# A change to a kernel

A Trainium2 kernel in raw Bass. Each change is traced through the code before it is run; then its result is given, and at the end why.

## The inputs

From the reference program:

~~~python
D_MODEL = 1024
BATCH = 1
SEQ = 256
DEPTH = 2
CHUNK = 64
N_A_LAYERS = max(1, DEPTH // 2)
N_B_LAYERS = DEPTH - N_A_LAYERS
N_HEADS = 16
HEAD_DIM = D_MODEL // N_HEADS
Q_BLOCK = 128
CONV_K = 31
N_EXPERTS = 16
N_GROUPS = 4
EXPERTS_PER_GROUP = N_EXPERTS // N_GROUPS
TOP_K = 2
D_EXPERT = D_MODEL
MOE_BLOCK = 256
ALPHA = (2.0 * DEPTH) ** 0.25
BETA = (8.0 * DEPTH) ** -0.25
LN_EPS = 1e-5
kernel_name = "yoco_conformer_fox_grouped_moe_deepnorm"
_drawn_inputs = setup_inputs
def setup_inputs(seed: int = 0) -> dict:
    key = jax.random.key(seed)
    ks = jax.random.split(key, 32)
    D, H, F, E = D_MODEL, N_HEADS, D_EXPERT, N_EXPERTS
    f32 = jnp.float32
    def nrm(i, shape, scale):
        return jax.random.normal(ks[i], shape, f32) * scale
    w_kvf = jnp.concatenate([
        nrm(20, (D, D), D ** -0.5),
        nrm(21, (D, D), BETA * D ** -0.5),
        nrm(22, (D, H), 0.1 * D ** -0.5)], axis=1)
    return {
        "x": nrm(0, (BATCH, SEQ, D), 1.0),
        "c": nrm(1, (BATCH, D), 1.0),
        "w_ada": nrm(2, (DEPTH, D, 6 * D), 0.1 * D ** -0.5),
        "b_ada": nrm(3, (DEPTH, 6 * D), 0.01),
        "ln_mix_g": 1.0 + nrm(4, (DEPTH, D), 0.02),
        "ln_mix_b": nrm(5, (DEPTH, D), 0.02),
        "ln_ffn_g": 1.0 + nrm(6, (DEPTH, D), 0.02),
        "ln_ffn_b": nrm(7, (DEPTH, D), 0.02),
        "w_pw1": nrm(8, (N_A_LAYERS, D, 2 * D), D ** -0.5),
        "b_pw1": nrm(9, (N_A_LAYERS, 2 * D), 0.01),
        "w_dw": nrm(10, (N_A_LAYERS, CONV_K, 1, D), CONV_K ** -0.5),
        "b_dw": nrm(11, (N_A_LAYERS, D), 0.01),
        "conv_ln_g": 1.0 + nrm(12, (N_A_LAYERS, D), 0.02),
        "conv_ln_b": nrm(13, (N_A_LAYERS, D), 0.02),
        "w_pw2": nrm(14, (N_A_LAYERS, D, D), BETA * D ** -0.5),
        "b_pw2": nrm(15, (N_A_LAYERS, D), 0.01),
        "w_ada_kv": nrm(16, (D, 2 * D), 0.1 * D ** -0.5),
        "b_ada_kv": nrm(17, (2 * D,), 0.01),
        "w_kvf": w_kvf,
        "b_f": 1.0 + 4.0 * jax.random.uniform(ks[23], (H,), f32),
        "w_q": nrm(24, (N_B_LAYERS, D, D), D ** -0.5),
        "w_o": nrm(25, (N_B_LAYERS, D, D), BETA * D ** -0.5),
        "router_w": nrm(26, (D, E), D ** -0.5),
        "router_b": nrm(27, (E,), 0.01),
        "w_gate": nrm(28, (DEPTH, E, D, F), D ** -0.5),
        "w_up": nrm(29, (DEPTH, E, D, F), D ** -0.5),
        "w_down": nrm(30, (DEPTH, E, F, D), BETA * F ** -0.5),
    }
def setup_inputs(seed=0):
    import zlib
    import numpy as np
    out = dict(_drawn_inputs(seed))
    spreads = {}
    factors = {'b_pw1': 3.617, 'conv_ln_g': 3.615, 'b_ada_kv': 4.046}
    for name, (base, spread) in spreads.items():
        noise = np.random.default_rng([zlib.crc32(name.encode()), seed]).standard_normal(out[name].shape)
        drawn = base * np.exp(spread * noise) if base else spread * noise
        out[name] = __import__('jax').numpy.asarray(drawn.astype(out[name].dtype))
    for name, factor in factors.items():
        out[name] = (out[name] * factor).astype(out[name].dtype)
    return out
~~~

## The kernel

This version passes the check below. Parts that the changes do not touch are left out, as marked.

~~~python
import collections
import math
from contextlib import ExitStack
import concourse.bass as bass
from concourse import mybir
F32 = mybir.dt.float32
I32 = mybir.dt.int32
ALU = mybir.AluOpType
ACT = mybir.ActivationFunctionType
AX = mybir.AxisListType
P = 128
BANK = 512
SLOTS = 32
STRIPS = 4
MOST_BLOCKS = 32
RING = 8
MASKED = -1e30
LN_EPS = 1e-5
def trunk_kernel(nc, x, c, w_ada, b_ada, ln_mix_g, ln_mix_b, ln_ffn_g, ln_ffn_b,
                 w_pw1, b_pw1, w_dw, b_dw, conv_ln_g, conv_ln_b, w_pw2, b_pw2,
                 w_ada_kv, b_ada_kv, w_kvf, b_f, w_q, w_o,
                 router_w, router_b, w_gate, w_up, w_down, out):
    DEPTH, E, D, F = w_gate.shape
    SEQ = x.shape[1]
    TAPS = w_dw.shape[1]
    HEADS = b_f.shape[0]
    HD = D // HEADS
    GROUPS, PER = 4, 4
    TT = SEQ // P
    KD = D // P
    KH = KD // 2
    HALF = D // 2
    PAD = TAPS - 1
    ALPHA = (2.0 * DEPTH) ** 0.25
    assert (D, F, TT, HD, E, DEPTH) == (1024, 1024, 2, 64, GROUPS * PER, 2)
    QUART = D // STRIPS
    NC = QUART // P
    assert HALF == BANK and SLOTS * STRIPS == P
    ROW_BA, ROW_BB, ROW_BDW, ROW_LNG, ROW_LNB = range(TAPS, TAPS + 5)
    NROWS = TAPS + 5
    FOURS = (TAPS + 3) // 4
    SHIFTED = SEQ + 4 * (FOURS - 1)
    ADA_G = 4
# ... lines 44 to 48 left out
    L_ADAKV = L_PW2 + 2
# ... lines 50 to 52 left out
    L_WK = L_ADA1_G1 + ADA_G
    L_WV = L_WK + 2
    L_WQ = L_WV + 2
    L_ADA1_G2 = L_WQ + 2
    L_WO = L_ADA1_G2 + ADA_G
    L_MOE1 = L_WO + 2
    LOADS = L_MOE1 + 6 * E
    EXTRA = 1
    home, earlier, visit, opens = [], [], [], {}
# ... lines 62 to 73 left out
        earlier.append(None if i in opens else last_in.get(s))
# ... lines 75 to 77 left out
    def frees(index):
        experts = sum(min(max(index + 1 - first, 0), 6 * E) for first in (L_MOE0, L_MOE1))
        of_expert = any(first <= index < first + 6 * E for first in (L_MOE0, L_MOE1))
        return of_expert, experts if of_expert else index + 1 - experts
    def halves(w):
        return w.rearrange("(h k p) f -> h p k f", h=2, p=P)
    def long_halves(w):
        return w.rearrange("(h p k) f -> h p k f", h=2, p=P)
# ... lines 86 to 98 left out
    ctx = ExitStack()
    with ctx:
        def sb(name, shape, dt=F32):
            return ctx.enter_context(nc.sbuf_tensor(name, shape, dt))
        def sem(name):
            return ctx.enter_context(nc.semaphore(name))
        def slot(index):
            return ring[:, home[index], :] if home[index] < RING else spare
# ... lines 107 to 122 left out
        before = sb("before", [P, P])
# ... lines 124 to 148 left out
        r_s = sb("r_s", [P, TT])
        r_n = sb("r_n", [P, E])
        r_start = sb("r_start", [P, E])
        r_all = sb("r_all", [P, 1])
        place = [sb(f"place{i}", [P, TT]) for i in range(2)]
        share = [sb(f"share{i}", [P, TT]) for i in range(2)]
        blocks_i = sb("blocks_i", [1, E + 1], I32)
        at = [0]
        def part(n, **kw):
            a = work[:, at[0]:at[0] + n]
            at[0] += n
            return a.rearrange(kw["to"], **{k: v for k, v in kw.items() if k != "to"}) if kw else a
        Xg = part(QUART)
        XT = part(QUART, to="p (c s) -> p c s", c=NC)
        hh = part(QUART)
        hhT = part(QUART, to="p (c s) -> p c s", c=NC)
        yb = part(QUART)
        G = part(TT * SLOTS, to="p (t s) -> p t s", t=TT)
        GW = [part(TT * P, to="p (t r s) -> p t r s", t=TT, r=STRIPS) for _ in range(2)]
        GWT = part(SEQ)
        r_over = part(E * SEQ // SLOTS, to="p (e m) -> p e m", e=E)
        r_before = part(E * E, to="p (e f) -> p e f", e=E)
        r_hit = part(TT * E, to="p (t e) -> p t e", t=TT)
        assert at[0] <= 7168 + KD * SEQ - EXTRA * KH * D
        spare = work[:, 7168 + KD * SEQ - KH * D:7168 + KD * SEQ]
        at[0] = 0
        U = part(KD * (SEQ + PAD + 1), to="p (k t) -> p k t", k=KD)
        CV = part(KD * SEQ, to="p (k t) -> p k t", k=KD)
        colrows = part(D)
        brow = part(D)
        SG = part(2 * SEQ, to="p (b t) -> p b t", b=2)
# ... lines 180 to 182 left out
        KT = part(KD * SEQ, to="p (k t) -> p k t", k=KD)
        QT = part(KD * SEQ, to="p (k t) -> p k t", k=KD)
        V = part(TT * D, to="p (t d) -> p t d", t=TT)
        fz = part(SEQ)
        fe = part(SEQ)
        fl = part(SEQ)
        nfc = part(SEQ)
        hflat = hs[:, :, :].rearrange("p t d -> p (t d)")
        PR = hflat[:, 0:1152].rearrange("p (b n) -> p b n", b=3)
        PRT = hflat[:, 1152:1920].rearrange("p (b n) -> p b n", b=2)
        at[0] = 3 * KD * SEQ
        ltok, fq, rmax, nmax, rsum, rinv = (part(TT * HEADS, to="p (t h) -> p t h", t=TT) for _ in range(6))
        PS = ctx.enter_context(nc.psum_tensor("PS", [P, 8, BANK], F32))
        B_GATE, B_UP, B_Y, B_M = 4, 5, 6, 7
        gate_ps, up_ps, X_ps, XT_ps = (PS[:, b, 0:QUART] for b in (4, 5, 6, 7))
        hhT_ps, y_ps, GWT_ps = gate_ps, up_ps, PS[:, 6, 0:SEQ]
        def sums(t, s):
            at = QUART * (STRIPS * t + s) if STRIPS == 2 else BANK * s + QUART * t
            return PS[:, at // BANK, at % BANK:at % BANK + QUART]
        landed = [sem(f"landed{i}") for i in range(RING + EXTRA)]
        half_free = sem("half_free")
# ... lines 204 to 264 left out
        sil_ready = sem("sil_ready")
        hh_ready = sem("hh_ready")
        hh_turned = sem("hh_turned")
        hhT_copied = sem("hhT_copied")
        GW_turned = sem("GW_turned")
        GWT_copied = sem("GWT_copied")
        down_half = sem("down_half")
        down_done = sem("down_done")
        none_pending = sem("none_pending")
        G_begun = sem("G_begun")
        GW_begun = sem("GW_begun")
        moved_on = sem("moved_on")
        counted = sem("counted")
        weighed = sem("weighed")
        sums_done = sem("sums_done")
        yb_copied = sem("yb_copied")
# ... lines 281 to 303 left out
        CONV_PE = (5, 6, 7)
        DVE_STEPS = (("u", 0), ("conv", (0,), 0, 11), ("u", 1), ("conv", (0, 1), (11, 0), 9), ("u", 2),
# ... lines 306 to 310 left out
        SHIFTS = 7
        def shifted(n):
            tile = hT[:, :, :].rearrange("p k t -> p (k t)")
            return tile[:, (n % SHIFTS) * SHIFTED:(n % SHIFTS + 1) * SHIFTED]
        def stacks(i):
            tile = hs[:, :, :].rearrange("p t d -> p (t d)")
            return tile[:, (i % 2) * D:(i % 2 + 1) * D].rearrange("p (g m c) -> p g m c", g=4, c=32)
        CONSTS = 26
        COLROWS = 16 * 5
        LATER = 16 * 9
        ROUTER = 16 * 6
        ROWS = 16 * 4
        SPREADS0 = 10
        COUNTED, WEIGHED = 6, 5
        block = ctx.enter_context(nc.Block())
        @block.sync
        def _(sp):
            def load(index, source):
                if index in opens:
                    sp.wait_ge(logits_done, opens[index] + 1)
                elif earlier[index] is not None:
                    of_expert, count = frees(earlier[index])
                    sp.wait_ge(expert_free if of_expert else half_free, count)
                where = slot(index)
                if len(source.shape) == 3:
                    where = where.rearrange("p (k f) -> p k f", k=source.shape[1])
                else:
                    where = where.rearrange("p (q c f) -> p q c f", q=source.shape[1], c=NC)
                sp.dma_start(where, source).then_inc(landed[home[index]], 16)
            def load_wide(index, w):
                for j in range(ADA_G):
                    load(index + j, w[j])
            def load_pair(index, w):
                for h in range(2):
                    load(index + h, w[h])
            def load_experts(index, l):
                for e in range(E):
                    for m, w in enumerate((gate_h, up_h, down_h)):
                        for h in range(2):
                            load(index + 6 * e + 2 * m + h, w[l * E + e, h])
            sp.dma_start(cact[:, :], c.rearrange("o (p k) -> (o p) k", p=P)).then_inc(c_in, 16)
            load_wide(L_ADA0_G0, wide_ada[0][0])
            load_wide(L_PW1, wide_pw1)
            load_wide(L_ADA0_G1, wide_ada[0][1])
            load_wide(L_ADA0_G2, wide_ada[0][2])
            load_pair(L_PW2, pw2_h)
            load_wide(L_ADAKV, wide_kv)
            load_wide(L_ADA1_G0, wide_ada[1][0])
            load_experts(L_MOE0, 0)
            load_wide(L_ADA1_G1, wide_ada[1][1])
            load_pair(L_WK, wk_h)
            load_pair(L_WV, wv_h)
            load_pair(L_WQ, wq_h)
            load_wide(L_ADA1_G2, wide_ada[1][2])
            load_pair(L_WO, wo_h)
            load_experts(L_MOE1, 1)
        @block.gpsimd
        def _(pool):
# ... lines 369 to 379 left out
            slots_i = hflat[:, 0:SLOTS].bitcast(I32)
            pool.iota(slots_i, [[1, SLOTS]], base=1, channel_multiplier=0).then_inc(consts, 1)
            limits_i = hflat[:, SLOTS:SLOTS + SEQ // SLOTS].bitcast(I32)
            pool.iota(limits_i, [[SLOTS, SEQ // SLOTS]], base=0, channel_multiplier=0).then_inc(consts, 1)
            pool.memset(ahead[:, :, :], float(SLOTS)).then_inc(consts, 1)
            for v in range(PER):
                last = pool.memset(later[:, :, v:v + 1], float(PER - 1 - v))
# ... lines 387 to 427 left out
            def pass_tiles_on(l):
                pool.wait_ge(routed, l + 1)
                for e in range(E):
                    blocks = pool.value_load(blocks_i[0:1, e:e + 1], min_val=1, max_val=SEQ // SLOTS)
                    pool.reg_add(n_pool, n_pool, blocks)
                    n = pool.snap(n_pool)
                    for used in (gate_half, gate_done, up_half, up_done, down_half, down_done):
                        pool.wait_ge(used, n)
                        pool.sem_inc(expert_free, 1)
# ... lines 437 to 444 left out
        def _(act):
            def load_bias(tile, w, n, signal):
                for q in range(4):
                    src = w.rearrange("(g q n) -> q g n", g=n, q=4)[q:q + 1]
                    act.dma_start(tile[32 * q:32 * q + 1, :, :], src).then_inc(signal, 16)
# ... lines 450 to 464 left out
            def copy_hT():
                for b in (0, 2):
                    act.wait_ge(h_turned, 4 * turned[0] + b + 1)
                    act.activation(hT[:, 2 * b:2 * b + 2, :], PS[:, b, :].rearrange("p (k t) -> p k t", k=2),
                                   ACT.Copy).then_inc(hT_copied, 1)
                turned[0] += 1
            norms = [0]
            def layer_norm_root():
# ... lines 473 to 477 left out
                for t in range(TT):
# ... lines 479 to 483 left out
                    else:
                        y, dst = PS[:, 2 * t:2 * t + 2, :].rearrange("p b n -> p (b n)"), hs[:, t, :]
                    act.activation(dst, y, ACT.Copy).then_inc(y_read, 1)
                for t in range(TT):
                    act.wait_ge(ln_var, norms[0] + 1)
                    act.activation(rstd[:, t:t + 1], mv[:, t, 1:2], ACT.Sqrt, bias=eps[:, 0:1]).then_inc(ln_sd, 1)
                    norms[0] += 1
            def moe(l):
                act.wait_ge(lmax_ready, l + 1)
                act.activation(r_ex[:, :, :], r_ex[:, :, :], ACT.Exp).then_inc(lexp_ready, 1)
                def take_x(n):
                    act.wait_ge(X_summed, n + l)
                    act.activation(Xg, X_ps, ACT.Copy).then_inc(X_copied, 1)
                def block_of(n):
                    act.wait_ge(gate_done, n)
                    act.activation(hh, gate_ps, ACT.Silu).then_inc(sil_ready, 1)
                    take_x(n + 1)
                    act.wait_ge(hh_turned, n)
                    act.activation(hhT.rearrange("p c s -> p (c s)"), hhT_ps, ACT.Copy).then_inc(hhT_copied, 1)
                    act.wait_ge(down_done, n)
                    act.activation(yb, y_ps, ACT.Copy).then_inc(yb_copied, 1)
                act.wait_ge(routed, l + 1)
                take_x(act.snap(n_act) + 1)
                blocks = act.value_load(blocks_i[0:1, E:E + 1], min_val=E, max_val=MOST_BLOCKS)
                with act.Fori(0, blocks):
                    block_of(act.snap(n_act) + 1)
                    act.reg_add(n_act, n_act, 1)
            n_act = ctx.enter_context(act.register("blocks_act"))
            act.reg_mov(n_act, 0)
            copy_hT()
            for f in range(KD):
                act.wait_ge(u_mm, f + 1)
                if f >= 2:
# ... lines 517 to 519 left out
            def take_shifted(n):
                act.wait_ge(u_shifted, n + 1)
                if n >= SHIFTS:
                    act.wait_ge(shift_used, n - SHIFTS + 1)
                act.activation(shifted(n), PS[:, 1 + n % 3, 0:SHIFTED], ACT.Copy).then_inc(shift_copied, 1)
            def take_conv(i):
                f = CONV_PE[i]
                act.wait_ge(shift_used, 4 * (i + 1))
                act.activation(CV[:, f, :], PS[:, f, 0:SEQ], ACT.Identity,
                               bias=colv[:, f, ROW_BDW:ROW_BDW + 1]).then_inc(conv_ready, 1)
# ... lines 530 to 549 left out
            for b in range(4):
                act.wait_ge(k_done, 1)
                act.activation(KT[:, 2 * b:2 * b + 2, :], PS[:, b, :].rearrange("p (k t) -> p k t", k=2),
                               ACT.Copy).then_inc(k_copied, 1)
            act.wait_ge(fz_ready, 1)
            act.activation(fe[0:HEADS, :], fe[0:HEADS, :], ACT.Exp, scale=-1.0).then_inc(fe_ready, 1)
# ... lines 556 to 558 left out
            for b in range(4):
                act.wait_ge(q_done, 1)
                act.activation(QT[:, 2 * b:2 * b + 2, :], PS[:, 4 + b, :].rearrange("p (k t) -> p k t", k=2),
                               ACT.Copy, scale=float(HD) ** -0.5).then_inc(q_copied, 1)
            def probs(h):
                act.wait_ge(nmax_ready, h + 1)
                act.activation(PR[:, h % 3, 0:P], PS[:, 4 + h % 2, 0:P], ACT.Exp, bias=nmax[:, 0, h:h + 1],
                               accum_out=rsum[:, 0, h:h + 1])
                act.activation(PR[:, h % 3, P:3 * P], PS[:, 4 + h % 2, P:3 * P], ACT.Exp,
                               bias=nmax[:, 1, h:h + 1], accum_out=rsum[:, 1, h:h + 1]).then_inc(exp_done, 1)
            def take_o(h):
                act.wait_ge(o_done, h + 1)
                r = HD * (h % 2)
                act.activation(hT[r:r + HD, h // 2, :], PS[r:r + HD, h % 2, 0:SEQ], ACT.Copy).then_inc(o_copied, 1)
            for i in range(HEADS + 3):
                if i < HEADS:
# ... lines 575 to 586 left out
        def _(pe):
            def quarter(index, k, n):
                return slot(index).rearrange("p (k f) -> p k f", k=n)[:, k, :]
            def arrived(index):
                pe.wait_ge(landed[home[index]], 16 * visit[index])
            owed = [0]
            def behind(ins):
                if owed[0]:
                    ins.then_inc(half_free, owed[0])
                    owed[0] = 0
            def ada_load(index, j, bank):
                arrived(index + j)
                for kk in range(2):
                    k = 2 * j + kk
                    for q in range(4):
                        last = pe.matmul(PS[32 * q:32 * q + 32, bank, :], crep[:, k, :],
                                         quarter(index + j, kk, 2)[:, q * BANK:(q + 1) * BANK],
                                         start=(k == 0), stop=(k == KD - 1), tile_position=(0, 32 * q))
                        if kk == q == 0:
                            behind(last)
                if j < ADA_G - 1:
                    last.then_inc(half_free, 1)
                else:
                    last.then_inc(ada_done, 1)
                    owed[0] = 1
            def ada(index, bank):
                for j in range(ADA_G):
                    ada_load(index, j, bank)
            spreads = [0]
            def spread_row(row, col=None):
                n = spreads[0]
                if n >= 2:
                    pe.wait_ge(spread_used, n - 1)
                for i in range(2):
                    r, v = row(i)
                    last = pe.matmul(PS[:, 4 + 2 * (n % 2) + i, :], ones[r:r + 1, :], v, start=True, stop=True)
                    if i == 0:
                        behind(last)
                last.then_inc(spread, 1)
                spreads[0] += 1
            def spread_mod(tile, v):
                def row(i):
                    q = 2 * (v % 2) + i
                    return 32 * q, tile[32 * q:32 * q + 1, v // 2, :]
                spread_row(row)
            def spread_ln(r):
                spread_row(lambda i: (32 * r, lnrows[32 * r:32 * r + 1, i * BANK:(i + 1) * BANK]))
            hs_turned = [0]
            def turn_h():
                n = hs_turned[0]
                pe.wait_ge(h_ready, 2 * n + 2)
                for b in range(4):
                    for k in (2 * b, 2 * b + 1):
                        for t in range(TT):
                            last = pe.transpose(PS[:, b, (k % 2) * SEQ + t * P:(k % 2) * SEQ + (t + 1) * P],
                                                hs[:, t, k * P:(k + 1) * P], ident[:, :])
                    last.then_inc(h_turned, 1)
                hs_turned[0] += 1
                pe.wait_ge(hT_copied, 4 * (n + 1))
            def project(index, banks, done=None, chunk_ready=None):
                for h in range(2):
                    arrived(index + h)
# ... lines 649 to 664 left out
            def project_T(index, banks, done):
# ... lines 666 to 679 left out
                owed[0] = 1
            def norm_spreads(l, which, ada_index=None):
                spread_mod(modv[l], (2, 5)[which])
                if ada_index is not None:
                    pe.wait_ge(y_read, TT * (2 * l + which + 1))
                    ada(ada_index, 0)
                pe.wait_ge(rows_in[l], ROWS)
                spread_ln(2 * which)
                spread_ln(2 * which + 1)
            def moe(index, l):
# ... lines 690 to 694 left out
                def zero_sums():
                    for b in range(4):
                        behind(pe.matmul(PS[:, b, :], ident[0:1, 1:2].to_broadcast([1, P]), hs[0:1, 0, 0:BANK],
                                         start=True, stop=False, skip_group_check=True))
# ... lines 699 to 715 left out
                def sum_x(n):
                    pe.wait_ge(G_built, n + l)
                    for t in range(TT):
                        for q in range(STRIPS):
                            last = pe.matmul(X_ps[SLOTS * q:SLOTS * (q + 1), :], G[:, t, :],
                                             hs[:, t, q * QUART:(q + 1) * QUART], start=(t == 0),
                                             stop=(t == TT - 1), tile_position=(0, SLOTS * q),
                                             skip_group_check=True)
                    last.then_inc(X_summed, 1)
                def turn_x(n):
                    pe.wait_ge(X_copied, n + l)
                    for cc in range(NC):
                        last = pe.transpose(XT_ps[:, cc * P:(cc + 1) * P], Xg[:, cc * P:(cc + 1) * P], ident[:, :])
                    last.then_inc(X_turned, 1)
                def strips(load, h, rows, dst, signal):
                    arrived(load + h)
                    for kk in range(KH):
                        q, cc = divmod(KH * h + kk, NC)
                        for s in range(STRIPS):
                            last = pe.matmul(dst[SLOTS * s:SLOTS * (s + 1), :], rows[:, cc, SLOTS * q:SLOTS * (q + 1)],
                                             quarter(load + h, kk, KH)[:, QUART * s:QUART * (s + 1)],
                                             start=(h == 0 and kk == 0), stop=(h == 1 and kk == KH - 1),
                                             tile_position=(0, SLOTS * s), skip_group_check=True)
                    last.then_inc(signal, 1)
                def turn_hh(n):
                    pe.wait_ge(hh_ready, n)
                    columns = hh.rearrange("s (p c) -> s c p", c=NC)
                    for cc in range(NC):
                        last = pe.transpose(hhT_ps[:, cc * P:(cc + 1) * P], columns[:, cc, :], ident[:, :])
                    last.then_inc(hh_turned, 1)
                def turn_gw(n):
                    pe.wait_ge(GW_built, n)
                    for t in range(TT):
                        last = pe.transpose(GWT_ps[:, t * P:(t + 1) * P],
                                            GW[0][:, t, :, :].rearrange("p r s -> p (r s)"), ident[:, :])
                    last.then_inc(GW_turned, 1)
                def combine(n, closes=False):
                    pe.wait_ge(yb_copied, n)
                    pe.wait_ge(GWT_copied, n)
                    for t in range(TT):
                        for s in range(STRIPS):
                            last = pe.matmul(sums(t, s),
                                      GWT[SLOTS * s:SLOTS * (s + 1), t * P:(t + 1) * P],
                                      yb[SLOTS * s:SLOTS * (s + 1), :], start=False,
                                      stop=(closes and t == TT - 1), tile_position=(SLOTS * s, 0),
                                      skip_group_check=True)
                            if closes and t == TT - 1:
                                last.then_inc(sums_done, 1)
                def block_of(n, load):
                    pe.wait_ge(XT_copied, n + l)
                    strips(load, 0, XT, gate_ps, gate_half)
                    combine(n)
                    strips(load, 1, XT, gate_ps, gate_done)
                    strips(load + 2, 0, XT, up_ps, up_half)
                    strips(load + 2, 1, XT, up_ps, up_done)
                    sum_x(n + 1)
                    turn_hh(n)
                    turn_x(n + 1)
                    turn_gw(n)
                    pe.wait_ge(hhT_copied, n)
                    strips(load + 4, 0, hhT, y_ps, down_half)
                    strips(load + 4, 1, hhT, y_ps, down_done)
                pe.wait_ge(routed, l + 1)
                sum_x(pe.snap(n_pe) + 1)
                turn_x(pe.snap(n_pe) + 1)
                for e in range(E):
                    blocks = pe.value_load(blocks_i[0:1, e:e + 1], min_val=1, max_val=SEQ // SLOTS)
                    with pe.Fori(0, blocks):
                        block_of(pe.snap(n_pe) + 1, index + 6 * e)
                        pe.reg_add(n_pe, n_pe, 1)
                combine(pe.snap(n_pe) + 1, closes=True)
            n_pe = ctx.enter_context(pe.register("blocks_pe"))
            pe.reg_mov(n_pe, 0)
            pe.wait_ge(consts, CONSTS)
            pe.wait_ge(c_spread, 1)
            ada_load(L_ADA0_G0, 0, 0)
            ada_load(L_ADA0_G0, 1, 0)
# ... lines 793 to 828 left out
            def shift_u(i):
                f = CONV_PE[i]
                pe.wait_ge(u_ready, f + 1)
                for q in range(4):
                    n = 4 * i + q
                    if n >= 3:
                        pe.wait_ge(shift_copied, n - 2)
                    for s in range(4):
                        last = pe.matmul(PS[32 * s:32 * s + 32, 1 + n % 3, 0:SHIFTED], ident[:, 32 * q:32 * q + 32],
                                         U[:, f, s:s + SHIFTED], start=True, stop=True, tile_position=(0, 32 * s),
                                         skip_group_check=True)
                    last.then_inc(u_shifted, 1)
            def conv_fours(i):
                f = CONV_PE[i]
                pe.wait_ge(stack_ready, i + 1)
                pe.wait_ge(shift_copied, 4 * i + 4)
                for m in range(FOURS):
                    for q in range(4):
                        last = pe.matmul(PS[32 * q:32 * q + 32, f, 0:SEQ], stacks(i)[:, q, m, :],
                                         shifted(4 * i + q)[:, 4 * m:4 * m + SEQ], start=(m == 0), stop=(m == FOURS - 1),
                                         tile_position=(0, 32 * q), skip_group_check=True)
                        if m == FOURS - 1:
                            last.then_inc(shift_used, 1)
# ... lines 852 to 935 left out
            def turn_probs(h):
                pe.wait_ge(p_ready, h + 1)
                for i in range(3):
                    last = pe.transpose(PS[:, 2 + h % 2, i * P:(i + 1) * P], PR[:, h % 3, i * P:(i + 1) * P], ident[:, :])
                last.then_inc(p_turned, 1)
            def weigh(h):
                pe.wait_ge(pT_copied, h + 1)
                if h >= 2:
                    pe.wait_ge(o_copied, h - 1)
                r = HD * (h % 2)
                o = PS[r:r + HD, h % 2, :]
                v = V[:, :, h * HD:(h + 1) * HD]
                pe.matmul(o[:, 0:P], v[:, 0, :], PRT[:, h % 2, 0:P], start=True, stop=True)
                pe.matmul(o[:, P:2 * P], v[:, 0, :], PRT[:, h % 2, P:2 * P], start=True, stop=False)
                pe.matmul(o[:, P:2 * P], v[:, 1, :], PRT[:, h % 2, 2 * P:3 * P], start=False,
                          stop=True).then_inc(o_done, 1)
# ... lines 952 to 970 left out
        def _(dve):
            chain = [0]
            def link(ins):
                chain[0] += 1
                ins.then_inc(dchain, 1)
                dve.wait_ge(dchain, chain[0])
            turned, adas, spreads, norms, ys = [0], [0], [0], [0], [0]
            def copy_hT():
                for b in (1, 3):
                    dve.wait_ge(h_turned, 4 * turned[0] + b + 1)
                    dve.tensor_copy(hT[:, 2 * b:2 * b + 2, :],
                                    PS[:, b, :].rearrange("p (k t) -> p k t", k=2)).then_inc(hT_copied, 1)
                turned[0] += 1
            def add_ada(tile, g, bank):
                adas[0] += 1
                dve.wait_ge(ada_done, adas[0])
                dve.scalar_tensor_tensor(out=tile[:, g, :], in0=tile[:, g, :], scalar=plus1[:, g:g + 1],
                                         in1=PS[:, bank, :], op0=ALU.add, op1=ALU.add).then_inc(ada_added, 1)
            def spread_banks():
                n = spreads[0]
                dve.wait_ge(spread, n + 1)
                spreads[0] += 1
                b = 4 + 2 * (n % 2)
                return PS[:, b:b + 2, :].rearrange("p b n -> p (b n)")
            def with_row(dst, src, op, done=None):
                row = spread_banks()
                for t in range(TT):
                    last = dve.tensor_tensor(dst[:, t, :], src[:, t, :], row, op)
                    if done is not None:
                        last.then_inc(done, 1)
                if done is not None:
                    return
                last.then_inc(spread_used, 1)
                dve.wait_ge(spread_used, spreads[0])
            def modulate():
                def by_chunk(a):
                    return a.rearrange("s (h p k) -> s h k p", h=2, k=KH)
                def chunks(t):
                    return hs[:, t, :].rearrange("s (h k p) -> s h k p", h=2, k=KH)
# ... lines 1010 to 1015 left out
                for t in range(TT):
                    dve.tensor_tensor(chunks(t), chunks(t), by_chunk(row), ALU.add).then_inc(h_ready, 1)
                hn[0] += 2
                dve.wait_ge(h_ready, hn[0])
                dve.sem_inc(spread_used, 1)
            hn = [0]
            def close_sublayer(ada_next=None, done=None):
                ys[0] += 1
                row = spread_banks()
# ... lines 1025 to 1050 left out
            def ranks(rank, compared, values, n):
                for d in range(1, n):
                    link(dve.tensor_tensor(compared[:, :, 0:n - d], values[:, :, 0:n - d], values[:, :, d:n], ALU.is_ge))
                    link(dve.tensor_tensor(rank[:, :, d:n], rank[:, :, d:n], compared[:, :, 0:n - d], ALU.add))
                    link(dve.tensor_tensor(rank[:, :, 0:n - d], rank[:, :, 0:n - d], compared[:, :, 0:n - d], ALU.subtract))
            def moe(l):
# ... lines 1057 to 1060 left out
                dve.tensor_tensor(r_ex[:, :, :], r_p[:, :, :], r_s[:, :].unsqueeze(2).to_broadcast([P, TT, E]),
                                  ALU.subtract).then_inc(lmax_ready, 1)
                dve.wait_ge(lexp_ready, l + 1)
                link(dve.tensor_reduce(r_s[:, :], r_ex[:, :, :], AX.X, ALU.add))
# ... lines 1065 to 1087 left out
                if l == 0:
                    dve.sem_inc(yb_copied, 1)
                    dve.sem_inc(GWT_copied, 1)
                dve.wait_ge(pos_done, l + 1)
                dve.wait_ge(sel_ready, l + 1)
                link(dve.tensor_tensor(r_over[:, :, :], PS[:, B_M, 0:E].unsqueeze(2).to_broadcast([P, E, SEQ // SLOTS]),
                                       limits[:, :].unsqueeze(1).to_broadcast([P, E, SEQ // SLOTS]), ALU.is_gt))
                link(dve.tensor_reduce(r_n[:, :], r_over[:, :, :], AX.X, ALU.add))
                dve.tensor_copy(blocks_i[:, 0:E], r_n[0:1, :]).then_inc(counted, 1)
                dve.tensor_reduce(r_all[:, :], r_n[:, :], AX.X, ALU.add).then_inc(counted, 1)
                link(dve.tensor_tensor(r_before[:, :, :], ahead[:, :, :],
                                       r_n[:, :].unsqueeze(1).to_broadcast([P, E, E]), ALU.mult))
                link(dve.tensor_reduce(r_start[:, :], r_before[:, :, :], AX.X, ALU.add))
                link(dve.scalar_tensor_tensor(out=r_pos[:, :, :],
                                              in0=PS[:, B_UP, 0:TT * E].rearrange("p (t e) -> p t e", t=TT), scalar=1.0,
                                              in1=r_start[:, :].unsqueeze(1).to_broadcast([P, TT, E]),
                                              op0=ALU.add, op1=ALU.add))
                link(dve.tensor_tensor(r_pos[:, :, :], r_pos[:, :, :], r_sel[:, :, :], ALU.mult))
                dve.tensor_reduce(place[0][:, :], r_pos[:, :, :], AX.X, ALU.max).then_inc(counted, 1)
                dve.tensor_reduce(place[1][:, :], r_pos[:, :, :], AX.X, ALU.add).then_inc(counted, 1)
                dve.wait_ge(counted, COUNTED * l + 4)
                dve.tensor_copy(blocks_i[:, E:E + 1], r_all[0:1, :]).then_inc(counted, 1)
                dve.tensor_tensor(place[1][:, :], place[1][:, :], place[0][:, :], ALU.subtract).then_inc(counted, 1)
                dve.wait_ge(counted, COUNTED * (l + 1))
                dve.sem_inc(routed, 1)
                def build_G(n):
                    for t in range(TT):
                        last = dve.tensor_scalar(G[:, t, :], slots[:, :], place[0][:, t:t + 1], None, ALU.is_equal)
                    last.then_inc(G_begun, 1)
                    dve.wait_ge(G_begun, n + l)
                    for t in range(TT):
                        last = dve.scalar_tensor_tensor(out=G[:, t, :], in0=slots[:, :], scalar=place[1][:, t:t + 1],
                                                        in1=G[:, t, :], op0=ALU.is_equal, op1=ALU.add)
                    last.then_inc(G_built, 1)
                def build_GW(n):
                    every = slots[:, :].unsqueeze(1).to_broadcast([P, STRIPS, SLOTS])
                    for i in range(2):
                        for t in range(TT):
                            last = dve.tensor_scalar(GW[i][:, t, :, :], every, place[i][:, t:t + 1], share[i][:, t:t + 1],
                                                     ALU.is_equal, ALU.mult)
                    last.then_inc(GW_begun, 1)
                    dve.wait_ge(GW_begun, n)
                    dve.tensor_tensor(GW[0], GW[0], GW[1], ALU.add).then_inc(GW_built, 1)
                def take_xT(n):
                    dve.wait_ge(X_turned, n + l)
                    dve.tensor_copy(XT.rearrange("p c s -> p (c s)"), XT_ps).then_inc(XT_copied, 1)
                def block_of(n):
                    build_GW(n)
                    for i in range(2):
                        last = dve.tensor_scalar(place[i][:, :], place[i][:, :], float(SLOTS), None, ALU.subtract)
                    last.then_inc(moved_on, 1)
                    dve.wait_ge(moved_on, n)
                    build_G(n + 1)
                    dve.wait_ge(up_done, n)
                    dve.wait_ge(sil_ready, n)
                    dve.tensor_tensor(hh, hh, up_ps, ALU.mult).then_inc(hh_ready, 1)
                    take_xT(n + 1)
                    dve.wait_ge(GW_turned, n)
                    dve.tensor_copy(GWT, GWT_ps).then_inc(GWT_copied, 1)
                build_G(dve.snap(n_dve) + 1)
                if l == 0:
                    add_ada(modv[1], 0, B_Y)
                dve.tensor_tensor(r_hit[:, :, :], r_pos[:, :, :],
                                  place[0][:, :].unsqueeze(2).to_broadcast([P, TT, E]), ALU.is_equal).then_inc(weighed, 1)
                dve.wait_ge(weighed, WEIGHED * l + 1)
                dve.tensor_tensor(r_hit[:, :, :], r_hit[:, :, :], r_wn[:, :, :], ALU.mult).then_inc(weighed, 1)
                dve.wait_ge(weighed, WEIGHED * l + 2)
                dve.tensor_reduce(share[0][:, :], r_hit[:, :, :], AX.X, ALU.add).then_inc(weighed, 1)
                dve.tensor_tensor(r_wn[:, :, :], r_wn[:, :, :], r_hit[:, :, :], ALU.subtract).then_inc(weighed, 1)
                dve.wait_ge(weighed, WEIGHED * l + 4)
                dve.tensor_reduce(share[1][:, :], r_wn[:, :, :], AX.X, ALU.add).then_inc(weighed, 1)
                dve.wait_ge(weighed, WEIGHED * (l + 1))
                take_xT(dve.snap(n_dve) + 1)
                blocks = dve.value_load(blocks_i[0:1, E:E + 1], min_val=E, max_val=MOST_BLOCKS)
                with dve.Fori(0, blocks):
                    block_of(dve.snap(n_dve) + 1)
                    dve.reg_add(n_dve, n_dve, 1)
            n_dve = ctx.enter_context(dve.register("blocks_dve"))
            dve.reg_mov(n_dve, 0)
            dve.memset(U[:, :, 0:PAD], 0.0)
            link(dve.memset(U[:, :, PAD + SEQ:PAD + SEQ + 1], 0.0))
            dve.wait_ge(consts, CONSTS)
            dve.wait_ge(c_acted, 1)
# ... lines 1171 to 1185 left out
            for step, f, *taps in DVE_STEPS:
                if step == "u":
                    dve.wait_ge(sig_ready, f + 1)
                    dve.scalar_tensor_tensor(out=U[:, f, PAD:PAD + SEQ], in0=PS[:, f, 0:SEQ],
                                             scalar=colv[:, f, ROW_BA:ROW_BA + 1], in1=SG[:, f % 2, :],
                                             op0=ALU.add, op1=ALU.mult).then_inc(u_ready, 1)
                    continue
                first, count = taps
# ... lines 1194 to 1217 left out
            for k in range(KD):
                dve.tensor_tensor(CV[:, k, :], CV[:, k, :], PS[:, 4, 0:SEQ], ALU.subtract).then_inc(cen_ready, 1)
            dve.wait_ge(cen_ready, KD)
            dve.wait_ge(csd_ready, 1)
# ... lines 1222 to 1242 left out
            dve.scalar_tensor_tensor(out=fl[0:HEADS, :], in0=fz[0:HEADS, :], scalar=0.0, in1=fe[0:HEADS, :],
                                     op0=ALU.min, op1=ALU.subtract).then_inc(logf_ready, 1)
            copy_hT()
            dve.wait_ge(logf_turned, 1)
# ... lines 1247 to 1251 left out
            def row_max(h):
                b = 4 + h % 2
                dve.wait_ge(s_done, h + 1)
                dve.tensor_reduce(rmax[:, 0, h:h + 1], PS[:, b, 0:P], AX.X, ALU.max)
                link(dve.tensor_reduce(rmax[:, 1, h:h + 1], PS[:, b, P:3 * P], AX.X, ALU.max))
                link(dve.tensor_tensor(rmax[:, :, h], rmax[:, :, h], fq[:, :, h], ALU.add))
                dve.tensor_tensor(nmax[:, :, h], fq[:, :, h], rmax[:, :, h], ALU.subtract).then_inc(nmax_ready, 1)
            def normalise(h):
                dve.wait_ge(exp_done, h + 1)
                link(dve.reciprocal(rinv[:, :, h], rsum[:, :, h]))
                dve.tensor_scalar(PR[:, h % 3, 0:P], PR[:, h % 3, 0:P], rinv[:, 0, h:h + 1], None, ALU.mult)
                dve.tensor_scalar(PR[:, h % 3, P:3 * P], PR[:, h % 3, P:3 * P], rinv[:, 1, h:h + 1], None,
                                  ALU.mult).then_inc(p_ready, 1)
            def copy_pT(h):
                dve.wait_ge(p_turned, h + 1)
                dve.tensor_copy(PRT[:, h % 2, :], PS[:, 2 + h % 2, 0:3 * P]).then_inc(pT_copied, 1)
# ... lines 1268 to 1280 left out
_INS = ["x", "c", "w_ada", "b_ada", "ln_mix_g", "ln_mix_b", "ln_ffn_g", "ln_ffn_b",
# ... lines 1282 to 1284 left out
def kernel(**inputs):
# ... lines 1286 to 1291 left out
    for name in _INS:
        a = _np.ascontiguousarray(inputs[name])
        arrays[f"in_{name}_dram"] = a
        args.append(nc.dram_tensor(f"in_{name}_dram", a.shape, _mybir.dt.from_np(a.dtype), kind="ExternalInput").ap())
    shape = arrays["in_x_dram"].shape
    args.append(nc.dram_tensor("out_0_dram", shape, _mybir.dt.float32, kind="ExternalOutput").ap())
# ... lines 1298 to 1301 left out
~~~

## The check

Each version is built for the chip and then run in the instruction-level simulator with its race detector on. The run must end, and the outputs must be finite and agree with the reference within bounds. A version can fail by a data race, a semaphore race, a deadlock, NaN or inf, wrong values, a read of memory that it has not written, or a refusal by the build. The simulator fills memory that was never written with NaN and refuses most reads of bytes that still belong to an earlier tile.

## Change 1, to the kernel above

~~~diff
--- before.py
+++ after.py
@@ -12,7 +12,6 @@
 BANK = 512
 SLOTS = 32
 STRIPS = 4
-MOST_BLOCKS = 32
 RING = 8
 MASKED = -1e30
 LN_EPS = 1e-5
@@ -149,10 +148,10 @@
         r_s = sb("r_s", [P, TT])
         r_n = sb("r_n", [P, E])
         r_start = sb("r_start", [P, E])
-        r_all = sb("r_all", [P, 1])
         place = [sb(f"place{i}", [P, TT]) for i in range(2)]
+        late = [sb(f"late{i}", [P, TT]) for i in range(2)]
         share = [sb(f"share{i}", [P, TT]) for i in range(2)]
-        blocks_i = sb("blocks_i", [1, E + 1], I32)
+        blocks_i = sb("blocks_i", [1, E], I32)
         at = [0]
         def part(n, **kw):
             a = work[:, at[0]:at[0] + n]
@@ -161,6 +160,8 @@
         Xg = part(QUART)
         XT = part(QUART, to="p (c s) -> p c s", c=NC)
         hh = part(QUART)
+        MOST = SEQ // SLOTS
+        hhT_all = part(MOST * QUART)
         hhT = part(QUART, to="p (c s) -> p c s", c=NC)
         yb = part(QUART)
         G = part(TT * SLOTS, to="p (t s) -> p t s", t=TT)
@@ -195,7 +196,7 @@
         PS = ctx.enter_context(nc.psum_tensor("PS", [P, 8, BANK], F32))
         B_GATE, B_UP, B_Y, B_M = 4, 5, 6, 7
         gate_ps, up_ps, X_ps, XT_ps = (PS[:, b, 0:QUART] for b in (4, 5, 6, 7))
-        hhT_ps, y_ps, GWT_ps = gate_ps, up_ps, PS[:, 6, 0:SEQ]
+        hhT_ps, y_ps, GWT_ps = (PS[:, b, QUART:2 * QUART] for b in (4, 5, 6))
         def sums(t, s):
             at = QUART * (STRIPS * t + s) if STRIPS == 2 else BANK * s + QUART * t
             return PS[:, at // BANK, at % BANK:at % BANK + QUART]
@@ -265,6 +266,7 @@
         sil_ready = sem("sil_ready")
         hh_ready = sem("hh_ready")
         hh_turned = sem("hh_turned")
+        hhT_kept = sem("hhT_kept")
         hhT_copied = sem("hhT_copied")
         GW_turned = sem("GW_turned")
         GWT_copied = sem("GWT_copied")
@@ -274,6 +276,8 @@
         G_begun = sem("G_begun")
         GW_begun = sem("GW_begun")
         moved_on = sem("moved_on")
+        late_on = sem("late_on")
+        combined = sem("combined")
         counted = sem("counted")
         weighed = sem("weighed")
         sums_done = sem("sums_done")
@@ -321,7 +325,7 @@
         ROUTER = 16 * 6
         ROWS = 16 * 4
         SPREADS0 = 10
-        COUNTED, WEIGHED = 6, 5
+        COUNTED, WEIGHED = 4, 7
         block = ctx.enter_context(nc.Block())
         @block.sync
         def _(sp):
@@ -494,22 +498,32 @@
                 def take_x(n):
                     act.wait_ge(X_summed, n + l)
                     act.activation(Xg, X_ps, ACT.Copy).then_inc(X_copied, 1)
-                def block_of(n):
+                def hidden_of(n, j):
                     act.wait_ge(gate_done, n)
                     act.activation(hh, gate_ps, ACT.Silu).then_inc(sil_ready, 1)
                     take_x(n + 1)
                     act.wait_ge(hh_turned, n)
-                    act.activation(hhT.rearrange("p c s -> p (c s)"), hhT_ps, ACT.Copy).then_inc(hhT_copied, 1)
+                    act.activation(hhT_all[:, bass.ds(j * QUART, QUART)], hhT_ps, ACT.Copy).then_inc(hhT_kept, 1)
+                def result_of(n, j):
+                    act.wait_ge(hhT_kept, n)
+                    act.activation(hhT.rearrange("p c s -> p (c s)"), hhT_all[:, bass.ds(j * QUART, QUART)],
+                                   ACT.Copy).then_inc(hhT_copied, 1)
                     act.wait_ge(down_done, n)
                     act.activation(yb, y_ps, ACT.Copy).then_inc(yb_copied, 1)
                 act.wait_ge(routed, l + 1)
                 take_x(act.snap(n_act) + 1)
-                blocks = act.value_load(blocks_i[0:1, E:E + 1], min_val=E, max_val=MOST_BLOCKS)
-                with act.Fori(0, blocks):
-                    block_of(act.snap(n_act) + 1)
-                    act.reg_add(n_act, n_act, 1)
+                for e in range(E):
+                    blocks = act.value_load(blocks_i[0:1, e:e + 1], min_val=1, max_val=MOST)
+                    with act.Fori(0, blocks) as j:
+                        hidden_of(act.snap(n_act) + 1, j)
+                        act.reg_add(n_act, n_act, 1)
+                    with act.Fori(0, blocks) as j:
+                        result_of(act.snap(m_act) + 1, j)
+                        act.reg_add(m_act, m_act, 1)
             n_act = ctx.enter_context(act.register("blocks_act"))
             act.reg_mov(n_act, 0)
+            m_act = ctx.enter_context(act.register("results_act"))
+            act.reg_mov(m_act, 0)
             copy_hT()
             for f in range(KD):
                 act.wait_ge(u_mm, f + 1)
@@ -761,17 +775,20 @@
                                       skip_group_check=True)
                             if closes and t == TT - 1:
                                 last.then_inc(sums_done, 1)
-                def block_of(n, load):
+                    if not closes:
+                        last.then_inc(combined, 1)
+                def hidden_of(n, load):
                     pe.wait_ge(XT_copied, n + l)
                     strips(load, 0, XT, gate_ps, gate_half)
-                    combine(n)
                     strips(load, 1, XT, gate_ps, gate_done)
                     strips(load + 2, 0, XT, up_ps, up_half)
                     strips(load + 2, 1, XT, up_ps, up_done)
                     sum_x(n + 1)
                     turn_hh(n)
                     turn_x(n + 1)
+                def result_of(n, load):
                     turn_gw(n)
+                    combine(n)
                     pe.wait_ge(hhT_copied, n)
                     strips(load + 4, 0, hhT, y_ps, down_half)
                     strips(load + 4, 1, hhT, y_ps, down_done)
@@ -779,13 +796,18 @@
                 sum_x(pe.snap(n_pe) + 1)
                 turn_x(pe.snap(n_pe) + 1)
                 for e in range(E):
-                    blocks = pe.value_load(blocks_i[0:1, e:e + 1], min_val=1, max_val=SEQ // SLOTS)
+                    blocks = pe.value_load(blocks_i[0:1, e:e + 1], min_val=1, max_val=MOST)
                     with pe.Fori(0, blocks):
-                        block_of(pe.snap(n_pe) + 1, index + 6 * e)
+                        hidden_of(pe.snap(n_pe) + 1, index + 6 * e)
                         pe.reg_add(n_pe, n_pe, 1)
-                combine(pe.snap(n_pe) + 1, closes=True)
+                    with pe.Fori(0, blocks):
+                        result_of(pe.snap(m_pe) + 1, index + 6 * e)
+                        pe.reg_add(m_pe, m_pe, 1)
+                combine(pe.snap(m_pe) + 1, closes=True)
             n_pe = ctx.enter_context(pe.register("blocks_pe"))
             pe.reg_mov(n_pe, 0)
+            m_pe = ctx.enter_context(pe.register("results_pe"))
+            pe.reg_mov(m_pe, 0)
             pe.wait_ge(consts, CONSTS)
             pe.wait_ge(c_spread, 1)
             ada_load(L_ADA0_G0, 0, 0)
@@ -1093,8 +1115,7 @@
                 link(dve.tensor_tensor(r_over[:, :, :], PS[:, B_M, 0:E].unsqueeze(2).to_broadcast([P, E, SEQ // SLOTS]),
                                        limits[:, :].unsqueeze(1).to_broadcast([P, E, SEQ // SLOTS]), ALU.is_gt))
                 link(dve.tensor_reduce(r_n[:, :], r_over[:, :, :], AX.X, ALU.add))
-                dve.tensor_copy(blocks_i[:, 0:E], r_n[0:1, :]).then_inc(counted, 1)
-                dve.tensor_reduce(r_all[:, :], r_n[:, :], AX.X, ALU.add).then_inc(counted, 1)
+                dve.tensor_copy(blocks_i[:, :], r_n[0:1, :]).then_inc(counted, 1)
                 link(dve.tensor_tensor(r_before[:, :, :], ahead[:, :, :],
                                        r_n[:, :].unsqueeze(1).to_broadcast([P, E, E]), ALU.mult))
                 link(dve.tensor_reduce(r_start[:, :], r_before[:, :, :], AX.X, ALU.add))
@@ -1105,8 +1126,7 @@
                 link(dve.tensor_tensor(r_pos[:, :, :], r_pos[:, :, :], r_sel[:, :, :], ALU.mult))
                 dve.tensor_reduce(place[0][:, :], r_pos[:, :, :], AX.X, ALU.max).then_inc(counted, 1)
                 dve.tensor_reduce(place[1][:, :], r_pos[:, :, :], AX.X, ALU.add).then_inc(counted, 1)
-                dve.wait_ge(counted, COUNTED * l + 4)
-                dve.tensor_copy(blocks_i[:, E:E + 1], r_all[0:1, :]).then_inc(counted, 1)
+                dve.wait_ge(counted, COUNTED * l + 3)
                 dve.tensor_tensor(place[1][:, :], place[1][:, :], place[0][:, :], ALU.subtract).then_inc(counted, 1)
                 dve.wait_ge(counted, COUNTED * (l + 1))
                 dve.sem_inc(routed, 1)
@@ -1123,7 +1143,7 @@
                     every = slots[:, :].unsqueeze(1).to_broadcast([P, STRIPS, SLOTS])
                     for i in range(2):
                         for t in range(TT):
-                            last = dve.tensor_scalar(GW[i][:, t, :, :], every, place[i][:, t:t + 1], share[i][:, t:t + 1],
+                            last = dve.tensor_scalar(GW[i][:, t, :, :], every, late[i][:, t:t + 1], share[i][:, t:t + 1],
                                                      ALU.is_equal, ALU.mult)
                     last.then_inc(GW_begun, 1)
                     dve.wait_ge(GW_begun, n)
@@ -1131,8 +1151,7 @@
                 def take_xT(n):
                     dve.wait_ge(X_turned, n + l)
                     dve.tensor_copy(XT.rearrange("p c s -> p (c s)"), XT_ps).then_inc(XT_copied, 1)
-                def block_of(n):
-                    build_GW(n)
+                def hidden_of(n):
                     for i in range(2):
                         last = dve.tensor_scalar(place[i][:, :], place[i][:, :], float(SLOTS), None, ALU.subtract)
                     last.then_inc(moved_on, 1)
@@ -1142,7 +1161,14 @@
                     dve.wait_ge(sil_ready, n)
                     dve.tensor_tensor(hh, hh, up_ps, ALU.mult).then_inc(hh_ready, 1)
                     take_xT(n + 1)
+                def result_of(n):
+                    build_GW(n)
+                    for i in range(2):
+                        last = dve.tensor_scalar(late[i][:, :], late[i][:, :], float(SLOTS), None, ALU.subtract)
+                    last.then_inc(late_on, 1)
+                    dve.wait_ge(late_on, n)
                     dve.wait_ge(GW_turned, n)
+                    dve.wait_ge(combined, n)
                     dve.tensor_copy(GWT, GWT_ps).then_inc(GWT_copied, 1)
                 build_G(dve.snap(n_dve) + 1)
                 if l == 0:
@@ -1156,14 +1182,22 @@
                 dve.tensor_tensor(r_wn[:, :, :], r_wn[:, :, :], r_hit[:, :, :], ALU.subtract).then_inc(weighed, 1)
                 dve.wait_ge(weighed, WEIGHED * l + 4)
                 dve.tensor_reduce(share[1][:, :], r_wn[:, :, :], AX.X, ALU.add).then_inc(weighed, 1)
+                for i in range(2):
+                    dve.tensor_copy(late[i][:, :], place[i][:, :]).then_inc(weighed, 1)
                 dve.wait_ge(weighed, WEIGHED * (l + 1))
                 take_xT(dve.snap(n_dve) + 1)
-                blocks = dve.value_load(blocks_i[0:1, E:E + 1], min_val=E, max_val=MOST_BLOCKS)
-                with dve.Fori(0, blocks):
-                    block_of(dve.snap(n_dve) + 1)
-                    dve.reg_add(n_dve, n_dve, 1)
+                for e in range(E):
+                    blocks = dve.value_load(blocks_i[0:1, e:e + 1], min_val=1, max_val=MOST)
+                    with dve.Fori(0, blocks):
+                        hidden_of(dve.snap(n_dve) + 1)
+                        dve.reg_add(n_dve, n_dve, 1)
+                    with dve.Fori(0, blocks):
+                        result_of(dve.snap(m_dve) + 1)
+                        dve.reg_add(m_dve, m_dve, 1)
             n_dve = ctx.enter_context(dve.register("blocks_dve"))
             dve.reg_mov(n_dve, 0)
+            m_dve = ctx.enter_context(dve.register("results_dve"))
+            dve.reg_mov(m_dve, 0)
             dve.memset(U[:, :, 0:PAD], 0.0)
             link(dve.memset(U[:, :, PAD + SEQ:PAD + SEQ + 1], 0.0))
             dve.wait_ge(consts, CONSTS)
~~~

### Trace

1. The hunks in order.
 - Constants: `MOST_BLOCKS` goes.
 - SBUF: `r_all` goes, `late[0..1]` comes, and `blocks_i` shrinks from E+1 to E.
 - `work`: `hhT_all` (8 × 256 floats) is inserted after `hh`, which moves every later part.
 - PSUM: `hhT_ps`, `y_ps`, `GWT_ps` move to columns 256:512 of banks 4, 5, 6.
 - Semaphores: `hhT_kept`, `late_on`, `combined` are new; `COUNTED, WEIGHED = 4, 7`.
 - ACT, PE and DVE: one block loop becomes, per expert, a `hidden_of` loop and a `result_of` loop, with counters `m_act`, `m_pe`, `m_dve`. `combine(n)` moves from between the two gate halves to after `turn_gw(n)`.
 - DVE routing: fewer `counted`, more `weighed` increments; `build_GW` uses `late`.

2. Space in `work`. Xg, XT, hh: 768. `hhT_all` to 2816, `hhT` to 3072, `yb` to 3328, `G` to 3392, two `GW` to 3904, `GWT` to 4160, `r_over` to 4288, `r_before` to 4544, `r_hit` to 4576. The assert limit is 7168 + 2048 − 4096 = 5120, which is also where `spare` begins. 4576 fits, so the ring's extra slot is untouched.

3. Do the moved parts clash with the other phases? They now lie over CV (2296 to 4344) and the start of `colrows` in layer 0 and over QT and V in layer 1. Those are consumed before the MoE sublayer's routing, which depends on the sublayer output. The initial writes of `yb` and `GWT` are in left-out lines of `moe`; they use the same names, so they follow the move.

4. Routing counts. `counted`: `blocks_i`, `place[0]`, `place[1]` make 3, and the wait is `COUNTED * l + 3`; the subtraction makes 4. `weighed`: `r_hit` twice, `share[0]`, `r_wn` give 4, `share[1]` 5, two `late` copies 7. At l = 1 the bases are 4 and 7. Both agree. `late` copies `place` before `hidden_of` decrements it, and `wait_ge(weighed, WEIGHED * (l + 1))` comes before the loop.

5. Does `late` stay in step with `place`? Block m lowers `late` by 32 once, after `build_GW(m)` has read it, and `late_on >= m` precedes the next read. With three blocks in an expert, `place` drops three times in the hidden loop and `late` drops three times in the result loop. The slot numbers for GW are those used for G.

6. Progress. Take blocks 1 and 2 of one expert. PE: gate, up, `sum_x(2)`, `turn_hh(1)`, `turn_x(2)`, gate, up, `sum_x(3)`, `turn_hh(2)`, `turn_x(3)`. DVE gives `G_built` 2, `hh_ready` 1, `XT_copied` 2, and so on. ACT gives Silu, `X_copied`, `hhT_kept`. Then `turn_gw(1)` needs `GW_built` 1; `combine(1)` needs `yb_copied` 1 and `GWT_copied` 1, both from the printed `sem_inc` lines. DVE then needs `GW_turned` 1 and `combined` 1. No cycle. The pool's waits use cumulative block counts that still reach n, in the order gate, up, down.

7. SBUF reuse. `GWT` m is written after `combined >= m`, so after the read of block m−1's copy. `yb` m follows `down_done` m, which PE reaches after `combine(m)`. `hhT` m+1 follows `down_done` m on ACT. `hh` n+1 follows `hh_turned` n. `GW` m+1 follows `GW_turned` m. `hhT_all[:, bass.ds(j * QUART, QUART)]` ends at 2048 for j = 7 and is written and read by ACT alone, with `hhT_kept >= n` between. These close.

8. Accumulate bits. A `start=True` into `gate_ps` clears bits for all of bank 4 but not data, as the Trainium skill's PSUM page states. No group stays open across another in banks 4 to 6: gate is closed before `turn_hh`, up before the result loop, X before `turn_gw`. Values therefore stay right.

9. Bank 4: what separates ACT's read of `hhT_ps` from PE's next gate strips? ACT: `act.wait_ge(hh_turned, n)`, then the copy from `PS[:, 4, 256:512]` with `.then_inc(hhT_kept, 1)`. Only ACT waits on `hhT_kept`. PE, after `turn_hh(n)` and `turn_x(n + 1)`, with a second block in the expert, waits `XT_copied >= n + 1 + l` and writes `PS[:, 4, 0:256]`. `XT_copied` comes from DVE after `X_turned`, which needs `X_copied`; ACT issued that copy before its `hh_turned` wait. So nothing in the chain contains the `hhT_ps` copy. The old PE waited `hhT_copied` n before its down strips and so before the next gate.

10. The columns are disjoint, so does it count? The PSUM page gives the collision unit as bank × 32-partition quadrant, with disjoint columns included, for TensorE writes against ScalarE reads. Both accesses span all four quadrants of bank 4. It needs an expert with two blocks: 512 assignments over 16 experts average 32, the block size, so any uneven routing gives one.

11. Bank 5 at an expert boundary. ACT waits `down_done` and copies `y_ps = PS[:, 5, 256:512]`. PE finishes the last result block and goes to the next expert: `XT_copied` already holds, gate strips go to bank 4, then `strips(load + 2, 0, XT, up_ps, up_half)` writes `PS[:, 5, 0:256]`. Formerly `combine(n)`, with `pe.wait_ge(yb_copied, n)`, stood before the up strips. Now, up to the closing `combine`, that wait comes only in `result_of`. The `landed` waits depend on loads and not on that copy. This second unordered pair occurs at all 15 boundaries of each layer, whatever the routing.

12. Would the two overlap in time? At bank 5, 32 gate matmuls stand between, so the short ACT copy likely ends first. At bank 4, `turn_x` and a DVE copy stand between. A check by actual overlap could miss both; a check by ordering finds them.

13. Bank 6 and other pairs. `turn_gw` follows `X_copied`. The next `sum_x` follows `G_built`, which DVE issues after its GWT copy. `turn_hh(n + 1)` follows `hh_ready`, whose Silu comes after ACT's earlier copy. `y_ps` m+1 follows `combine(m + 1)` and its `yb_copied` wait. These close.

14. Weighing. Counts, space, values and progress hold. The remaining faults are the unordered same-bank accesses: bank 4 within a two-block expert is met first, bank 5 at each boundary is independent of routing. Byte ranges are disjoint, so a detector that looked only at bytes would let it pass. The forecast is a PSUM bank conflict, with real doubt because the timing gap favours a clean run.

Verdict before the run: it fails with a data race (chance of passing: 42 in 100).

### Result

The version failed with a data race.

~~~text
PsumBankConflict: PSUM bank conflict (core 0): PE WRITE(PS) and the earlier Activation READ(PS) both use PSUM bank 5, partitions 0-31, and nothing orders them: the earlier instruction is Activation instruction #80 and engine PE is only synchronized with Activation instructions through #79.
Prior Instruction I-1557 : ACT Activation wait:S[down_done]>=R[Activation_tmp_1544] out=[dt.float32@work_set+3072:[[9216, 128], [1, 256]]] in=[dt.float32@PS_set+2816:[[4096, 128], [1, 256]], 0, 1, 0] func=ActivationFunctionType.Copy  update:S[yb_copied]++1
Current Instruction I-4510 :  PE Matmult wait:S[landed8]>=16 out=[dt.float32@PS_set+2560:[[4096, 32], [1, 256]]] in=[dt.float32@work_set+5120:[[9216, 128], [1, 256]], dt.float32@work_set+256:[[9216, 128], [1, 32]]] start_tensor_calc=True stop_tensor_calc=False tile_size=(128, 32) tile_position=(0, 0) 
~~~

## Trying a fix

Step 11 found this: in bank 5, `yb` copy I-1557 (Activation #80) reads `y_ps`, while PE's I-4510, synchronized through #79, writes `up_ps`. PE must wait for `yb_copied` after each result. Step 9's bank 4 pair needs the same through `hhT_kept`.

~~~diff
--- before.py
+++ after.py
@@ -787,4 +787,5 @@
                     turn_hh(n)
                     turn_x(n + 1)
+                    pe.wait_ge(hhT_kept, n)
                 def result_of(n, load):
                     turn_gw(n)
@@ -793,4 +794,5 @@
                     strips(load + 4, 0, hhT, y_ps, down_half)
                     strips(load + 4, 1, hhT, y_ps, down_done)
+                    pe.wait_ge(yb_copied, n + 1)
                 pe.wait_ge(routed, l + 1)
                 sum_x(pe.snap(n_pe) + 1)
~~~

The printed initial increment makes `yb_copied` reach n + 1 with copy n, so later up strips follow the `y_ps` read. `hhT_kept` n orders the next gate strips after the `hhT_ps` read. ACT needs only signals that PE posts before each wait, so no cycle appears. In layer 1 both counts continue with their block counters. Left-out lines touching the moved `work` parts, or a later conflict that the first stop hid, are the remaining risk; a pass is likely. Chance of passing: 86 in 100.

The patched version passed the check.

The run confirms the patched version in the simulator; it was not run on a chip. The two waits cure the named bank 5 pair and order bank 4, but no run tested either alone. They order more than needed: inside an expert `turn_gw` of the next block now waits for the `yb` copy, and at a boundary the next gate strips do too, so those overlaps are given up.

## Why change 1 failed

The deciding rule is the message's, agreeing with the Trainium skill's PSUM page: bank × quadrant counts, even at disjoint columns. In the passing kernel two PE waits protected these lines, `yb_copied` before the up strips and `hhT_copied` before the next block's gate strips. By that page a chip is exposed as well: overlapping accesses raise `PSUM_COLLISION` and can corrupt the read; whether they overlap is not run.

The trace in hindsight. Step 11 decided it. Step 14 is false in "bank 4 within a two-block expert is met first"; the run reported bank 5 first. Step 11's own "whatever the routing" already made bank 5 the certain fault. The bank 4 pair of step 9 is also unordered by the printed lines, but no message names it; the patched version orders it with `pe.wait_ge(hhT_kept, n)`. The result settles step 14's doubt: the check goes by bank and by ordering, and neither the disjoint columns nor the timing gap let the version pass. It also bears out step 2's sums: `yb` at 3072, `spare` at 5120. Step 3 rested partly on left-out lines.

To carry over. When one loop is split in two and a wait moves with a block into the second, check, between iterations of each loop as well as where one loop follows the other, that any two engines' accesses to one PSUM bank and 32-partition quadrant are still ordered, whatever their columns.
